# A change to a kernel

A Trainium2 kernel in raw Bass. Each change is traced through the code before it is run; then its result is given, and at the end why.

## The inputs

From the reference program:

~~~python
D_MODEL = 1024
BATCH = 1
SEQ = 1024
DEPTH = 2
EPS = 1e-6
D_MIX = D_MODEL
SSD_HEADS = 8
SSD_HEAD_DIM = 64
SSD_INNER = SSD_HEADS * SSD_HEAD_DIM
SSD_GROUPS = 2
SSD_HPG = SSD_HEADS // SSD_GROUPS
SSD_STATE = 128
SSD_CONV = 4
SSD_CHUNK = 128
SSD_XBC = SSD_INNER + 2 * SSD_GROUPS * SSD_STATE
DT_MIN = 0.001
DT_MAX = 0.1
MLA_HEADS = 4
MLA_NOPE = 64
MLA_ROPE = 32
MLA_V = 64
MLA_Q_RANK = 256
MLA_KV_RANK = 128
ROPE_THETA = 10000.0
MAX_POS_OFFSET = 1024
SWA_HEADS = 4
SWA_KV_HEADS = 2
SWA_HEAD_DIM = 64
WINDOW = 128
ATTN_BLOCK = 128
SSD_IN = SSD_INNER + SSD_XBC + SSD_HEADS
MLA_IN = MLA_Q_RANK + MLA_KV_RANK + MLA_ROPE
SWA_IN = (SWA_HEADS + 2 * SWA_KV_HEADS) * SWA_HEAD_DIM
D_IN = SSD_IN + MLA_IN + SWA_IN
D_FF = 2816
FFN_CONV = 3
kernel_name = "hybrid_ssd_mla_swa_convffn_adaln"
~~~

The reference program's inputs, by name, type and shape:

~~~text
x: float32 [1, 1024, 1024]
c: float32 [1, 1024]
positions: int32 [1, 1024]
ada_w: float32 [2, 1024, 6144]
ada_b: float32 [2, 6144]
norm1_g: float32 [2, 1024]
norm2_g: float32 [2, 1024]
w_in: float32 [2, 1024, 2472]
ssd_conv_w: float32 [2, 4, 1024]
ssd_conv_b: float32 [2, 1024]
ssd_dt_bias: float32 [2, 8]
ssd_a_log: float32 [2, 8]
ssd_d: float32 [2, 8]
ssd_norm_g: float32 [2, 512]
mla_q_norm_g: float32 [2, 256]
mla_w_uq: float32 [2, 256, 384]
mla_kv_norm_g: float32 [2, 128]
mla_w_ukv: float32 [2, 128, 512]
swa_sinks: float32 [2, 4]
w_out: float32 [2, 1024, 1024]
ffn_w_up: float32 [2, 1024, 5632]
ffn_conv_w: float32 [2, 3, 5632]
ffn_conv_b: float32 [2, 5632]
ffn_w_down: float32 [2, 2816, 1024]
final_norm_g: float32 [1024]
~~~

## The kernel

This version passes the check below. Parts that the changes do not touch are left out, as marked.

~~~python
from contextlib import ExitStack
import numpy as np
import concourse.bass as bass
from concourse import mybir
F32 = mybir.dt.float32
F32R = mybir.dt.float32r
I32 = mybir.dt.int32
ALU = mybir.AluOpType
ACT = mybir.ActivationFunctionType
AX = mybir.AxisListType
P = 128
T = 1024
D = 1024
KT = D // P
DEPTH = 2
EPS = 1e-6
HALF = 512
BLK = 128
NB = T // BLK
SSD_HEADS, SSD_INNER, SSD_XBC = 8, 512, 1024
MLA_H, MLA_NOPE, MLA_ROPE, MLA_V = 4, 64, 32, 64
MLA_QR, MLA_KVR = 256, 128
# ... lines 23 to 34 left out
MLA_SCALE = float((MLA_NOPE + MLA_ROPE) ** -0.5)
# ... lines 36 to 49 stand in the diff
     [(0, COL_DT, 8), (64, COL_KR, 32), (96, COL_KR + 16, 16), (112, COL_KR, 16)]]
# ... lines 51 to 53 left out
T_MISC, T_XBC, T_Z = 4, 8, 16
# ... lines 55 to 58 left out
R_N1, R_N2, R_ADAB, R_CW, R_CB, R_SN, R_QN, R_KN, R_END = 0, 8, 16, 64, 96, 104, 108, 110, 111
FR = 88
def build(nc, x, c, positions, ada_w, ada_b, norm1_g, norm2_g, w_in, ssd_conv_w, ssd_conv_b,
# ... lines 62 to 64 left out
    K = 1024
    base = 16512
    at = {"x": base, "h": base + 32 * K, "hl": base + 96 * K, "raw": base + 112 * K,
          "e": base + 120 * K, "f": base + 184 * K}
    def place(name, shape, dt, offset):
        return nc.alloc_sbuf_tensor_at(name, shape, dt, offset=offset)
# ... lines 71 to 77 left out
    xT = place("xT", [P, KT, T], F32, at["x"])
    hHi = place("hHi", [P, KT, T], F32R, at["h"])
    hLo = place("hLo", [P, KT, T], F32R, at["h"] + 32 * K)
    raw = [place(f"raw{s}", [P, 1024], F32, at["raw"] + 4 * K * s) for s in range(2)]
    wHi = [place(f"wHi{s}", [P, 1024], F32R, at["hl"] + 8 * K * s) for s in range(2)]
    wLo = [place(f"wLo{s}", [P, 1024], F32R, at["hl"] + 8 * K * s + 4 * K) for s in range(2)]
    nt = [place(f"nt{i}", [P, T], F32, at["f"] + 4 * K * i) for i in range(4)]
    cs = place("cs", [P, T], F32, at["f"] + 16 * K)
    E = [at["e"] + 4 * K * i for i in range(16)]
# ... lines 87 to 89 left out
    sv = place("swaV", [P, T], F32, E[3])
    misc = place("misc", [P, T], F32, E[4])
    cq = place("cq", [P, 2, T], F32, E[5])
    ckv = place("ckv", [P, T], F32, E[7])
    xbc = place("xbc", [P, 8, T], F32, E[8])
    zs = place("zs", [P, 4, T], F32, X4)
    sHi = place("swaHi", [P, 2, T], F32R, E[4])
    sLo = place("swaLo", [P, 2, T], F32R, E[6])
    mHi = place("mlaHi", [P, 2, T], F32R, E[0])
# ... lines 99 to 113 stand in the diff
    pt = [place(f"probT{i}", [P, T], F32, at["hl"] + 8 * K + 4 * K * i) for i in range(2)]
    xd = place("xdt", [P, NB, 8, 64], F32, R[0])
    xe = place("xdtEnd", [P, NB, 8, 64], F32, R[4])
    bt = [place(f"Btok{g}", [P, NB, P], F32, R[8 + g]) for g in range(2)]
    Mt = [place(f"Mt{i}", [P, 4, P], F32, R[10] + 2 * K * i) for i in range(2)]
# ... lines 119 to 124 stand in the diff
    dte = place("dte", [P, NB, 8], F32, R[14] + 1280 + 512)
    gHi = [[place(f"gHi{q}{k}", [P, T], F32R, E[4 * q + 2 * k]) for k in range(2)] for q in range(2)]
# ... lines 127 to 129 left out
    ident = small("ident", [P, P])
    band = small("band", [P, 2, P])
    caus01 = small("caus01", [P, P])
    prm = small("prm", [P, R_END + 1])
    ffp = small("ffp", [P, 2 * FR])
    mod = small("mod", [P, ADA_TILES])
    scl = small("scl", [P, 2, KT])
    cact = small("cact", [P, KT])
# ... lines 138 to 142 left out
    rst = small("rst", [P, 16])
    fng = small("fng", [P, KT])
    bank = [nc.alloc_psum_tensor(f"bank{i}", [P, 1024], F32) for i in range(4)]
    def half(pair, i):
        return bank[pair][:, HALF * i:HALF * (i + 1)]
    xtail = nc.dram_tensor("xtail", [P, 4, T], F32, kind="Internal").ap()
# ... lines 149 to 165 left out
    with ExitStack() as st:
# ... lines 167 to 169 left out
        with nc.Block() as block:
# ... lines 171 to 230 left out
            def _(dve):
# ... lines 232 to 255 left out
                for i in range(2 * KT):
                    g, k = divmod(i, KT)
                    if k == 0:
                        ins = dve.tensor_scalar(adas[g][:], adaw[i][:], cact[:, 0:1], None, ALU.mult)
                    else:
                        dve.wait_ge(s["ada_done"], i)
                        ins = dve.scalar_tensor_tensor(out=adas[g][:], in0=adaw[i][:], scalar=cact[:, k:k + 1], in1=adas[g][:],
                                                       op0=ALU.mult, op1=ALU.add)
                    ins.then_inc(s["ada_done"], 1)
# ... lines 265 to 271 stand in the diff
        misc_clear dt_abs dt_exp dt_sum dt_ln dt_ready
        mn_sq mn_sum mn_rstd mn_dve mp_full mp_q mp_kv rope_dve
# ... lines 274 to 280 stand in the diff
        def of_layer(w):
            return w[bass.ds(layer, 1)]
        w_in_l, ada_l, out_l = of_layer(w_in), of_layer(ada_w), of_layer(w_out)
# ... lines 284 to 290 left out
        def run_mlp(eng, up, finish, down):
# ... lines 292 to 309 left out
            finish(NG - 1, 0)
# ... lines 311 to 317 stand in the diff
            if u >= 4 * MLA_H:
# ... lines 319 to 337 left out
        with nc.Block() as block:
            @block.sync
            def _(sp):
# ... lines 341 to 355 left out
                def load_pack(n, kind, m):
# ... lines 357 to 359 left out
                    sem = s[f"raw_loaded{n % 2}"]
                    dst = raw[n % 2][:].rearrange("p (k m) -> p k m", k=KT)
                    if kind == "win":
                        w = w_in_l.rearrange("o (k p) m -> p (o k) m", p=P)
                        for a, b, width in WIN_COLS[m]:
                            sp.dma_start(dst[:, :, a:a + width], w[:, :, b:b + width]).then_inc(sem, 16)
                    else:
                        w = out_l.rearrange("o (k p) m -> p (o k) m", p=P)
# ... lines 368 to 374 stand in the diff
                        else:
# ... lines 376 to 393 stand in the diff
                        sp.wait_ge(s["sd_y"], NB)
                        sp.dma_start(xT[:, 4:8, :], xtail).then_inc(s["tail_loaded"], 16)
# ... lines 396 to 418 left out
                    eng.tensor_tensor(wLo[slot][:], raw[slot][:], fview(wHi[slot][:]), ALU.subtract).then_inc(s["split_lo"], 1)
# ... lines 420 to 442 left out
            @block.tensor
# ... lines 444 to 458 stand in the diff
                pe.transpose(bank[3][:, 0:R_END], nt[3][0:R_END, 0:P], ident[0:R_END, 0:R_END])
# ... lines 460 to 465 left out
                def norm_sum(i):
# ... lines 467 to 471 left out
                    for b in range(NB):
# ... lines 473 to 537 stand in the diff
                    for h in range(SWA_H):
                        r = slice(64 * (h // 2), 64 * (h // 2) + 64)
                        o = bank[i % 2][:, h * 256 + (0 if i else BLK):(h + 1) * 256]
                        last = mm(o, sq[r, h % 2, i * BLK:(i + 1) * BLK], sk[r, lo:(i + 1) * BLK], start=True, stop=True)
# ... lines 542 to 547 stand in the diff
                    for h in range(SWA_H):
# ... lines 549 to 551 left out
                    last.then_inc(s["sw_t"], 1)
# ... lines 553 to 562 stand in the diff
                                      svt[:, i - 1 + b, (h // 2) * 64:(h // 2) * 64 + 64], start=b == (0 if i else 1), stop=b == 1)
# ... lines 564 to 607 left out
                def ml_out(u):
                    i, h = divmod(u, MLA_H)
# ... lines 610 to 617 stand in the diff
                    last.then_inc(s["ml_o"], 1)
# ... lines 619 to 628 left out
                        to_features(u // 4 - 1, "ml_x", "ml_lo", "ml_y")
# ... lines 630 to 636 stand in the diff
                pe.wait_ge(s["sd_c"], 1)
                pe.wait_ge(s["ml_lo"], NB)
                mm(half(3, 1)[:, 0:64], ident[:, P - 1:P].to_broadcast([P, P]), adt[:, :, 0:8], start=True, stop=True).then_inc(s["sd_t"], 1)
# ... lines 640 to 649 left out
                for g in range(2):
                    pe.wait_ge(s["sd_xd"], 3 + g)
# ... lines 652 to 657 stand in the diff
# ... lines 658 to 666 left out
# ... lines 667 to 675 stand in the diff
                def sd_back(v):
                    ch, g = divmod(v, 2)
                    if g == 0:
                        pe.wait_ge(s["sd_h"], 1 + 2 * ch)
# ... lines 680 to 691 left out
                for v in range(2 * NB):
# ... lines 693 to 730 stand in the diff
                        j, col = m // 4, (m % 4) * P
                        if m % 4 == 0:
                            pe.wait_ge(s["split_lo"], down_pack(G) + j + 1)
# ... lines 734 to 753 left out
# ... lines 754 to 768 stand in the diff
                            pool.wait_ge(s["ada_prod"], r - j)
                            pool.wait_ge(s["ada_used"], r)
                            pool.tensor_tensor(acc, acc, w, ALU.add).then_inc(s["ada_used"], 1)
# ... lines 772 to 785 left out
# ... lines 786 to 793 stand in the diff
                        act.wait_ge(s["x_updated"], k + 1)
# ... lines 795 to 813 left out
                def silu_of(j):
                    act.wait_ge(s[f"pair_free{j % 2}"], (T_XBC + j) // 2 + 1)
                    A(xbc[:, j, :], xbc[:, j, :], ACT.Silu).then_inc(s["xbc_act"], 1)
                for n in range(N_WIN):
# ... lines 818 to 823 stand in the diff
                        dst = ([sq[:, 0, :], sq[:, 1, :], sk[:], sv[:], misc[:], cq[:, 0, :], cq[:, 1, :], ckv[:]])[m]
# ... lines 825 to 830 stand in the diff
                            A(hp[:, 1:2], hp[:, 1:2], ACT.Exp).then_inc(s["dt_exp"], 1)
                            act.wait_ge(s["dt_sum"], 1)
                            A(nt[3][0:8, :], nt[2][0:8, :], ACT.Ln).then_inc(s["dt_ln"], 1)
# ... lines 834 to 839 left out
                    else:
                        if m == T_Z:
# ... lines 842 to 864 stand in the diff
# ... lines 865 to 897 left out
                for u in range(4 * NB):
# ... lines 899 to 901 left out
# ... lines 902 to 907 stand in the diff
                A(aend[:], half(3, 1)[:, 0:64].rearrange("p (b r) -> p b r", b=NB), ACT.Copy).then_inc(s["sd_c"], 1)
                act.wait_ge(s["sd_c"], 2)
                A(dec[:], aend[:], ACT.Exp).then_inc(s["sd_c"], 1)
# ... lines 911 to 915 left out
                for v in range(2 * NB):
                    ch, g = divmod(v, 2)
# ... lines 918 to 924 left out
# ... lines 925 to 937 stand in the diff
# ... lines 938 to 965 left out
            def _(dve):
# ... lines 967 to 998 left out
                dve.tensor_tensor(mod[:, 0:ADA_FIRST], mod[:, 0:ADA_FIRST], prm[:, R_ADAB:R_ADAB + ADA_FIRST], ALU.add).then_inc(s["mod_first"], 1)
# ... lines 1000 to 1003 left out
                def dt_work():
# ... lines 1005 to 1024 left out
                    for b in range(NB):
# ... lines 1026 to 1033 stand in the diff
                    for d in (1, 2, 3):
                        if d > 1:
                            dve.wait_ge(s["conv_tap"], 2 * j + d - 1)
                        col = R_CW + (3 - d) * 8 + j
# ... lines 1038 to 1050 stand in the diff
                    ins.then_inc(s["rope_dve"], 1)
                    dve.wait_ge(s["rope_dve"], n)
                rope(dve.tensor_tensor(rt[a, :], misc[b, :], cs[b, :], ALU.mult), 1)
                rope(dve.tensor_tensor(kh[0][a, :], misc[a, :], cs[a, :], ALU.mult), 2)
                for n, h in enumerate((1, 2, 3, 0)):
# ... lines 1056 to 1062 stand in the diff
                    dve.tensor_tensor(qh[h][a, :], ps[a, :], cs[a, :], ALU.mult).then_inc(s["mp_q"], 1)
                    dve.wait_ge(s["mp_q"], 3 * h + 2)
                    dve.tensor_tensor(qh[h][a, :], qh[h][a, :], rt[a, :], ALU.add).then_inc(s["mp_q"], 1)
# ... lines 1066 to 1135 left out
                for u in range(4 * NB):
# ... lines 1137 to 1140 left out
                        ml_norm(u // 4 - 1)
# ... lines 1142 to 1151 stand in the diff
                dve.wait_ge(s["sd_c"], 2)
                dve.tensor_tensor(dte[:], aend[:], adt[:, :, 0:8], ALU.subtract).then_inc(s["sd_xe0"], 1)
                dve.memset(hst[0][:], 0.0).then_inc(s["sd_h"], 1)
# ... lines 1155 to 1176 left out
                    dve.tensor_tensor(Mt[v % 2][:], Mt[v % 2][:], cbm[v % 2][:].unsqueeze(1).to_broadcast([P, 4, P]), ALU.mult).then_inc(s["sd_M"], 1)
# ... lines 1178 to 1182 left out
                    dve.tensor_tensor(new[:], old[:], dec[:, ch, :].unsqueeze(2).to_broadcast([P, 8, 64]), ALU.mult).then_inc(s["sd_h"], 1)
                    dve.wait_ge(s["sd_h"], 2 + 2 * ch)
                    dve.wait_ge(s["sd_st"], 2 * ch + 2)
                    dve.tensor_tensor(new[:], new[:], half(ch % 2, 1).rearrange("p (h d) -> p h d", h=8), ALU.add).then_inc(s["sd_h"], 1)
# ... lines 1187 to 1193 left out
                    dve.tensor_tensor(xbc[:, 0:4, c0], xbc[:, 0:4, c0], zs[:, :, c0], ALU.mult).then_inc(s["sd_y"], 1)
                for v in range(2 * NB):
                    mix(v)
                    if v % 2:
                        if v // 2 < NB - 1:
                            next_state(v // 2)
# ... lines 1200 to 1215 stand in the diff
                    dve.wait_ge(s["pack_used"], N_OUT0 + m + 1)
                    if m == 4:
                        dve.wait_ge(s["tail_loaded"], 16)
# ... lines 1219 to 1290 left out
                    dve.tensor_tensor(nt[2][:], nt[2][:], nt[k % 2][:], ALU.add).then_inc(s["acc"], 1)
# ... lines 1292 to 1349 left out
~~~

## The check

Each version is built for the chip and then run in the instruction-level simulator with its race detector on. The run must end, and the outputs must be finite and agree with the reference within bounds. A version can fail by a data race, a semaphore race, a deadlock, NaN or inf, wrong values, a read of memory that it has not written, or a refusal by the build. The simulator fills memory that was never written with NaN and refuses most reads of bytes that still belong to an earlier tile.

## Change 1, to the kernel above

~~~diff
--- before.py
+++ after.py
@@ -36,14 +36,14 @@
 SWA_SCALE = float(SWA_D ** -0.5)
 NEG = -1.0e30
 N_WIN = 20
-ADA_SCAN = (2, 6, 12)
+ADA_AT = (1, 6, 7)
 PACKS = [("win", t) for t in range(N_WIN)] + [("out", m) for m in range(KT)]
 N_PRE = len(PACKS)
 N_OUT0 = N_PRE - KT
 WIN_AT = {PACKS[n][1]: n for n in range(N_PRE) if PACKS[n][0] == "win"}
 ADA_FIRST = 2 * KT
 ADA_TILES = 6 * KT
-ADA_PACKS = ADA_TILES
+ADA_PACKS = 4 * KT
 WIN_COLS = (
     [[(0, COL_SQ, 64), (64, COL_SQ + 128, 64)], [(0, COL_SQ + 64, 64), (64, COL_SQ + 192, 64)],
      [(0, COL_SK, 128)], [(0, COL_SV, 128)],
@@ -99,15 +99,15 @@
     mLo = place("mlaLo", [P, 2, T], F32R, E[2])
     yHi = place("ssdHi", [P, 4, T], F32R, E[12])
     yLo = place("ssdLo", [P, 4, T], F32R, E[8])
-    adaAcc = nt[0:2]
+    adaE = [place(f"adaE{k}", [P, D], F32, E[8 + k]) for k in range(KT)]
     R = [at["h"] + 4 * K * i for i in range(16)]
     qh = [place(f"mlaQ{h}", [P, T], F32, R[h]) for h in range(4)]
     kh = [place(f"mlaK{h}", [P, T], F32, R[4 + h]) for h in range(4)]
     vt = place("mlaV", [P, NB, 256], F32, R[8])
-    svt = place("swaVtok", [P, NB, P], F32, R[10])
+    svt = place("swaVtok", [P, NB, P], F32, E[3])
     rt = place("ropeTmp", [P, T], F32, R[11])
-    wuq = place("wuq", [P, 2, MLA_H, P], F32, R[12])
-    wukv = place("wukv", [P, MLA_H, P], F32, R[13])
+    wuq = place("wuq", [P, 2, MLA_H, P], F32, at["f"] + 12 * K)
+    wukv = place("wukv", [P, MLA_H, P], F32, at["f"] + 8 * K)
     otok = [place(f"otok{i}", [P, 256], F32, R[14] + K * i) for i in range(2)]
     stat = place("stat", [P, 3, 6, 4], F32, R[15])
     pr = [place(f"prob{i}", [P, T], F32, at["hl"] + 4 * K * i) for i in range(2)]
@@ -119,6 +119,7 @@
     Cs = [place(f"Cdec{i}", [P, 4, P], F32, R[11] + 2 * K * i) for i in range(2)]
     hst = [place(f"hstate{i}", [P, 8, 64], F32, R[12] + 2 * K * i) for i in range(2)]
     cbm = [place(f"cbm{i}", [P, P], F32, R[13] + 512 * i) for i in range(2)]
+    sqc = [place(f"sqc{i}", [P, 4, P], F32, R[15] + 2 * K * i) for i in range(2)]
     adt = place("adt", [P, NB, 40], F32, R[14])
     aend = place("aend", [P, NB, 8], F32, R[14] + 1280)
     dec = place("dec", [P, NB, 8], F32, R[14] + 1280 + 256)
@@ -265,7 +266,7 @@
                 dve.wait_ge(s["ada_sum"], 2)
                 dve.tensor_copy(mod[:, 0:ADA_FIRST], bank[2][:, 0:ADA_FIRST])
     names = """raw_loaded0 raw_loaded1 split_hi split_lo pack_used params_loaded uproj_loaded
-        tail_saved tail_loaded params_transposed params_copied mod_first mod_rest ada_loaded0 ada_loaded1 ada_part ada_used ada_prod dve_step act_step
+        tail_saved tail_loaded params_transposed params_copied mod_first mod_rest ada_loaded0 ada_loaded1 ada_early ada_early_loaded0 ada_early_loaded1 ada_part ada_used ada_prod dve_step act_step
         n1_sq n1_acc n1_sum n1_rstd n1_spread n1_scaled n1_hi n1_lo
         n2_sq n2_acc n2_sum n2_rstd n2_spread n2_scaled n2_hi n2_lo
         pair_free0 pair_free1 conv_base conv_tap xbc_act
@@ -274,7 +275,7 @@
         sw_vt sw_vcopied sw_s sw_m sw_n sw_e sw_t sw_ca sw_cd sw_o sw_x sw_y sw_hi sw_lo
         ml_s ml_n ml_e ml_t ml_ca ml_cd ml_o ml_x ml_y ml_hi ml_lo
         sd_xe sd_xe0 sd_t sd_c sd_xt sd_xd sd_bt sd_bc sd_cb sd_seg sd_dec sd_M sd_yd sd_eb sd_cs sd_st sd_y
-        sd_h sd_sq sd_ss sd_rstd sd_rd sd_hi sd_lo
+        sd_h sd_sq sd_ss sd_rstd sd_spread sd_rd sd_hi sd_lo
         x_updated down_full down_free0 down_free1 up_base up_tap up_silu up_mul up_hi up_lo""".split()
     with nc.Fori(0, DEPTH) as layer, ExitStack() as st:
         s = sems(st, names)
@@ -311,7 +312,7 @@
             down(NG - 2, 1, ("down", NG - 1))
             down(NG - 1, 0, None)
         def ada_at(j):
-            return half(3, 0)[:, 256 + KT * j:256 + KT * (j + 1)] if j < 3 else half(2, 0)[:, 256 + KT * (j - 3):256 + KT * (j - 2)]
+            return (half(3, 1) if j < 2 else half(3, 0))[:, 256 + KT * j:256 + KT * (j + 1)]
         def nothing(G, par):
             pass
         def copiers(u):
@@ -368,7 +369,7 @@
                         sp.dma_start(dst, w[:, :, m * P:(m + 1) * P]).then_inc(sem, 16)
                 def load_ada():
                     for r in range(ADA_PACKS):
-                        j, k = divmod(r, KT)
+                        j, k = 2 + r // KT, r % KT
                         if r < 2:
                             sp.wait_ge(s["split_hi"], N_WIN - 1 + r)
                             sp.wait_ge(s["split_lo"], N_WIN - 1 + r)
@@ -376,18 +377,27 @@
                             sp.wait_ge(s["ada_used"], r - 1)
                         w, col = (ada_l, (j + 2) * D) if j < 4 else (ada_next, (j - 4) * D)
                         sp.dma_start(raw[r % 2][:], w[:, k * P:(k + 1) * P, col:col + D].rearrange("o p m -> (o p) m")).then_inc(s[f"ada_loaded{r % 2}"], 16)
+                def load_early(j):
+                    for k in range(KT):
+                        if j:
+                            sp.wait_ge(s["ada_early"], k + 1)
+                        sp.dma_start(adaE[k][:], ada_l[:, k * P:(k + 1) * P, (j + 2) * D:(j + 3) * D].rearrange("o p m -> (o p) m")).then_inc(s[f"ada_early_loaded{j}"], 16)
                 for n, (kind, m) in enumerate(PACKS):
-                    if kind == "win" and m == T_XBC:
-                        sp.wait_ge(s["n1_lo"], KT)
-                        sp.dma_start(xtail, xT[:, 4:8, :]).then_inc(s["tail_saved"], 16)
-                    if n == N_OUT0:
-                        sp.wait_ge(s["pack_used"], N_OUT0)
+                    if kind == "win" and m in (2, 4):
+                        load_early(m // 2 - 1)
+                    if kind == "win" and m == N_WIN - 2:
+                        sp.wait_ge(s["dt_ready"], 1)
+                        sp.wait_ge(s["mn_sum"], 1)
                         for k in range(2):
                             wq = of_layer(mla_w_uq)[:, k * P:(k + 1) * P, :].rearrange("o p (h d) -> p (o h) d", h=MLA_H)
                             sp.dma_start(wuq[:, k, :, 0:96], wq).then_inc(s["uproj_loaded"], 16)
                             sp.dma_start(wuq[:, k, :, 96:112], wq[:, :, 80:96]).then_inc(s["uproj_loaded"], 16)
                             sp.dma_start(wuq[:, k, :, 112:128], wq[:, :, 64:80]).then_inc(s["uproj_loaded"], 16)
                         sp.dma_start(wukv[:], of_layer(mla_w_ukv).rearrange("o p (h d) -> p (o h) d", h=MLA_H)).then_inc(s["uproj_loaded"], 16)
+                    if kind == "win" and m == T_XBC:
+                        sp.wait_ge(s["n1_lo"], KT)
+                        sp.dma_start(xtail, xT[:, 4:8, :]).then_inc(s["tail_saved"], 16)
+                    if n == N_OUT0:
                         load_ada()
                         sp.wait_ge(s["ada_used"], ADA_PACKS)
                     if n == N_OUT0 + 2:
@@ -444,15 +454,31 @@
             def _(pe):
                 mm = pe.matmul
                 ones = caus01[:, P - 1:P]
-                def dense(pair, w_hi, w_lo, r_hi, r_lo, kts, k_ready=None):
+                def dense_step(pair, k, w_hi, w_lo, r_hi, r_lo, first, last_k):
+                    for q, (w, r) in enumerate(((w_hi, r_hi), (w_hi, r_lo), (w_lo, r_hi))):
+                        for hf in range(2):
+                            last = mm(half(pair, hf), w(k), r(k)[:, HALF * hf:HALF * (hf + 1)],
+                                      start=first and q == 0, stop=last_k and q == 2)
+                    return last
+                def dense(pair, w_hi, w_lo, r_hi, r_lo, kts):
                     for k in range(kts):
-                        if k_ready is not None:
-                            pe.wait_ge(s[k_ready], k + 1)
-                        for q, (w, r) in enumerate(((w_hi, r_hi), (w_hi, r_lo), (w_lo, r_hi))):
-                            for hf in range(2):
-                                last = mm(half(pair, hf), w(k), r(k)[:, HALF * hf:HALF * (hf + 1)],
-                                          start=k == 0 and q == 0, stop=k == kts - 1 and q == 2)
+                        last = dense_step(pair, k, w_hi, w_lo, r_hi, r_lo, k == 0, k == kts - 1)
                     return last
+                def dense_two(n0, r_hi, r_lo, ks, k_ready):
+                    for t, k in [(0, ks[0]), (0, ks[1])] + [(t, ks[i + 2 - 2 * t]) for i in range(KT - 2) for t in (0, 1)] + [(1, ks[-2]), (1, ks[-1])]:
+                        if t == 0 and k in k_ready:
+                            pe.wait_ge(s[k_ready[k][0]], k_ready[k][1])
+                        if k == ks[0]:
+                            pe.wait_ge(s["split_lo"], n0 + t + 1)
+                        last = dense_step(t, k, tile_of(t, wHi), tile_of(t, wLo), r_hi, r_lo, k == ks[0], k == ks[-1])
+                        if k == ks[-1]:
+                            last.then_inc(s["pack_used"], 1)
+                def tile_of(n, w):
+                    return lambda k: w[n % 2][:, k * P:(k + 1) * P]
+                def h_hi(k):
+                    return hHi[:, k, :]
+                def h_lo(k):
+                    return hLo[:, k, :]
                 def spread(out_, column):
                     return mm(out_, column.to_broadcast([P, P]), ident[:], start=True, stop=True)
                 pe.wait_ge(s["params_loaded"], 16 * 15)
@@ -473,65 +499,63 @@
                         last = spread(bank[2][:, b * P:(b + 1) * P], rst[:, b:b + 1])
                     last.then_inc(s[f"n{i}_spread"], 1)
                 def ada_sum(j):
-                    pe.wait_ge(s["ada_used"], KT * (j + 1))
+                    pe.wait_ge(s["ada_early" if j < 2 else "ada_used"], KT * (j % 2 + 1 if j < 2 else j - 1))
                     for m in range(KT):
-                        last = mm(ada_at(j)[:, m:m + 1], adaAcc[j % 2][:, m * P:(m + 1) * P],
+                        last = mm(ada_at(j)[:, m:m + 1], nt[(2 if j < 2 else 0) + j % 2][:, m * P:(m + 1) * P],
                                   caus01[:, P - 1:P], start=True, stop=True)
                     last.then_inc(s["ada_part"], 1)
-                def tile_of(n, w):
-                    return lambda k: w[n % 2][:, k * P:(k + 1) * P]
                 norm_sum(1)
-                for n, (kind, m) in enumerate(PACKS[:N_OUT0]):
-                    pe.wait_ge(s["split_lo"], n + 1)
-                    if m >= 2:
-                        pe.wait_ge(s[f"pair_free{m % 2}"], m // 2)
-                    dense(m % 2, tile_of(n, wHi), tile_of(n, wLo), lambda k: hHi[:, k, :], lambda k: hLo[:, k, :],
-                          KT, "n1_lo" if m == 0 else None).then_inc(s["pack_used"], 1)
+                dense_two(0, h_hi, h_lo, range(KT), {k: ("n1_lo", k + 1) for k in range(KT)})
+                for m in range(2, N_WIN):
+                    pe.wait_ge(s["split_lo"], m + 1)
+                    pe.wait_ge(s[f"pair_free{m % 2}"], m // 2)
+                    dense(m % 2, tile_of(m, wHi), tile_of(m, wLo), h_hi, h_lo, KT).then_inc(s["pack_used"], 1)
+                    if m == 4:
+                        pe.wait_ge(s["params_copied"], 4)
+                        ada_sum(0)
+                        ada_sum(1)
+                    if m == 13:
+                        pe.wait_ge(s["mn_sq"], 3)
+                        for b in range(NB):
+                            for k in range(2):
+                                mm(half(2, 0)[:, b:b + 1], nt[k][:, b * P:(b + 1) * P], ones, start=k == 0, stop=k == 1)
+                            last = mm(half(2, 0)[:, NB + b:NB + b + 1], nt[2][:, b * P:(b + 1) * P], ones, start=True, stop=True)
+                        last.then_inc(s["mn_sum"], 1)
+                    if m == 15:
+                        pe.wait_ge(s["mod_rest"], 1)
+                        pe.wait_ge(s["mn_rstd"], 3)
+                        for b in range(2 * NB):
+                            last = spread(bank[2 + b // NB][:, (b % NB) * P:(b % NB + 1) * P], rst[:, b:b + 1])
+                        last.then_inc(s["mn_sum"], 1)
+                    if m == 17:
+                        pe.wait_ge(s["mn_dve"], 3)
+                        for b in range(NB):
+                            last = pe.transpose(bank[3][:, b * P:(b + 1) * P], sv[:, b * P:(b + 1) * P], ident[:])
+                        last.then_inc(s["sw_vt"], 1)
                 pe.wait_ge(s["pair_free0"], 10)
                 pe.wait_ge(s["pair_free1"], 10)
-                pe.wait_ge(s["mn_sq"], 2)
-                for b in range(NB):
-                    for k in range(2):
-                        mm(half(0, 0)[:, b:b + 1], nt[k][:, b * P:(b + 1) * P], ones, start=k == 0, stop=k == 1)
-                pe.wait_ge(s["mn_sq"], 3)
-                for b in range(NB):
-                    last = mm(half(0, 0)[:, NB + b:NB + b + 1], nt[2][:, b * P:(b + 1) * P], ones, start=True, stop=True)
-                last.then_inc(s["mn_sum"], 1)
-                pe.wait_ge(s["mn_rstd"], 3)
-                for b in range(2 * NB):
-                    last = spread(bank[1 + b // NB][:, (b % NB) * P:(b % NB + 1) * P], rst[:, b:b + 1])
-                last.then_inc(s["mn_sum"], 1)
-                pe.wait_ge(s["params_copied"], 4)
-                for b in range(NB):
-                    last = pe.transpose(bank[3][:, b * P:(b + 1) * P], sv[:, b * P:(b + 1) * P], ident[:])
-                last.then_inc(s["sw_vt"], 1)
                 pe.wait_ge(s["uproj_loaded"], 16 * 7)
-                pe.wait_ge(s["mn_dve"], 2)
+                pe.wait_ge(s["sw_vcopied"], 1)
                 for h in range(MLA_H):
-                    if h >= 2:
-                        pe.wait_ge(s["mp_q"], 3 * (h - 1))
-                        pe.wait_ge(s["mp_kv"], h - 1)
                     for hf in range(2):
                         for k in range(2):
-                            last = mm(half(h % 2, hf), wuq[:, k, h, :], cq[:, k, HALF * hf:HALF * (hf + 1)], start=k == 0, stop=k == 1)
+                            last = mm(half(h, hf), wuq[:, k, h, :], cq[:, k, HALF * hf:HALF * (hf + 1)], start=k == 0, stop=k == 1)
                     last.then_inc(s["mp_full"], 1)
-                pe.wait_ge(s["mn_dve"], 3)
                 for h in range(MLA_H):
-                    pe.wait_ge(s["mp_kv"], 3 + h)
-                    if h < 2:
-                        pe.wait_ge(s["mp_q"], 3 * (3 + h))
+                    pe.wait_ge(s["mp_kv"], h + 1)
+                    pe.wait_ge(s["mp_q"], 3 * (h + 1))
                     for hf in range(2):
-                        last = mm(bank[h % 2][0:64, HALF * hf:HALF * (hf + 1)], wukv[:, h, 0:64], ckv[:, HALF * hf:HALF * (hf + 1)], start=True, stop=True)
+                        last = mm(bank[h][0:64, HALF * hf:HALF * (hf + 1)], wukv[:, h, 0:64], ckv[:, HALF * hf:HALF * (hf + 1)], start=True, stop=True)
                     last.then_inc(s["mp_full"], 1)
                 for u in range(2):
                     pe.wait_ge(s["mp_kv"], 7 + u)
                     for b in range(4 * u, 4 * u + 4):
-                        last = mm(bank[u][:, (b % 4) * 256:(b % 4 + 1) * 256], ckv[:, b * P:(b + 1) * P], wukv[:, :, 64:128],
+                        last = mm(bank[2 + u][:, (b % 4) * 256:(b % 4 + 1) * 256], ckv[:, b * P:(b + 1) * P], wukv[:, :, 64:128],
                                   start=True, stop=True)
                     last.then_inc(s["mp_full"], 1)
                 def sw_scores(i):
                     if i < 2:
-                        pe.wait_ge(s["mp_kv"], 9 + i)
+                        pe.wait_ge(s["mp_kv"], 5 + i)
                     else:
                         pe.wait_ge(s["sw_m"], i - 1)
                     lo = max(i - 1, 0) * BLK
@@ -542,6 +566,8 @@
                     last.then_inc(s["sw_s"], 1)
                 def sw_transposes(i):
                     pe.wait_ge(s["sw_e"], i + 1)
+                    if i == 0:
+                        pe.wait_ge(s["mp_kv"], 10)
                     if i >= 1:
                         pe.wait_ge(s["sw_ca"], i)
                         pe.wait_ge(s["sw_cd"], i)
@@ -553,10 +579,10 @@
                 def sw_out(i):
                     pe.wait_ge(s["sw_ca"], i + 1)
                     pe.wait_ge(s["sw_cd"], i + 1)
-                    if i == 0:
-                        pe.wait_ge(s["sw_vcopied"], 1)
-                    else:
+                    if i >= 1:
                         pe.wait_ge(s["sw_x"], i)
+                    if i == 4:
+                        ada_sum(2)
                     for h in range(SWA_H):
                         for b in range(0 if i else 1, 2):
                             last = mm(half(3, 0)[:, h * 64:(h + 1) * 64], pt[i % 2][:, (2 * h + b) * P:(2 * h + b + 1) * P],
@@ -610,8 +636,8 @@
                     copies_done(pe, u)
                     if h == 0:
                         pe.wait_ge(s["ml_x" if i else "sw_x"], i if i else NB)
-                        if i in (0, 4, 6):
-                            ada_sum((0, 4, 6).index(i))
+                        if i in ADA_AT:
+                            ada_sum(3 + ADA_AT.index(i))
                     for b in range(i + 1):
                         last = mm(half(3, 0)[:, h * 64:(h + 1) * 64], pt[u % 2][:, b * P:(b + 1) * P],
                                   vt[:, b, h * 64:(h + 1) * 64], start=b == 0, stop=b == i)
@@ -630,7 +656,7 @@
                 ml_out(4 * NB - 1)
                 to_features(NB - 1, "ml_x", "ml_lo", "ml_y")
                 pe.wait_ge(s["dt_ready"], 1)
-                pe.wait_ge(s["mod_rest"], 1)
+                pe.wait_ge(s["mod_rest"], 3)
                 for b in range(NB):
                     last = pe.transpose(half(3, 0)[:, b * 40:(b + 1) * 40], cs[0:40, b * P:(b + 1) * P], ident[0:40, 0:40])
                 last.then_inc(s["sd_t"], 1)
@@ -652,6 +678,12 @@
                     for b in range(NB):
                         last = pe.transpose(bank[g][:, b * P:(b + 1) * P], xbc[:, 4 + g, b * P:(b + 1) * P], ident[:])
                     last.then_inc(s["sd_xt"], 1)
+                def square_sums(ch):
+                    pe.wait_ge(s["sd_sq"], ch + 1)
+                    for g in range(2):
+                        for k in range(2):
+                            last = mm(half(2, 1)[:, 256 + NB * g + ch:257 + NB * g + ch], sqc[ch % 2][:, 2 * g + k, :], ones, start=k == 0, stop=k == 1)
+                    last.then_inc(s["sd_ss"], 1)
                 def sd_front(v):
                     ch, g = divmod(v, 2)
                     c0 = slice(ch * BLK, (ch + 1) * BLK)
@@ -667,9 +699,11 @@
                     last.then_inc(s["sd_bc"], 1)
                     if v >= 2:
                         pe.wait_ge(s["sd_M"], v - 1)
-                    if v in ADA_SCAN:
-                        ada_sum(3 + ADA_SCAN.index(v))
+                    if v % 2 and ch >= 4:
+                        square_sums(ch - 4)
                     mm(half(2, v % 2)[:, 0:P], xbc[:, 4 + g, c0], xbc[:, 6 + g, c0], start=True, stop=True).then_inc(s["sd_cb"], 1)
+                    if ch == NB - 1:
+                        return
                     if g == 0 and ch >= 2:
                         pe.wait_ge(s["sd_h"], 2 * ch - 1)
                     mm(half(ch % 2, 1)[:, g * 256:(g + 1) * 256], bt[g][:, ch, :], xe[:, ch, 4 * g:4 * g + 4, :], start=True, stop=True).then_inc(s["sd_st"], 1)
@@ -693,38 +727,32 @@
                     sd_back(v)
                     if v + 2 < 2 * NB:
                         sd_front(v + 2)
-                for g in range(2):
-                    pe.wait_ge(s["sd_sq"], 2 * g + 2)
-                    for b in range(NB):
-                        for k in range(2):
-                            last = mm(half(2, 1)[:, 256 + NB * g + b:257 + NB * g + b], nt[2 * g + k][:, b * P:(b + 1) * P], ones,
-                                      start=k == 0, stop=k == 1)
-                last.then_inc(s["sd_ss"], 1)
+                pe.wait_ge(s["sd_M"], 2 * NB)
+                for ch in range(NB - 4, NB):
+                    square_sums(ch)
+                y_hi = [yHi[:, j, :] for j in range(4)] + [mHi[:, j, :] for j in range(2)] + [sHi[:, j, :] for j in range(2)]
+                y_lo = [yLo[:, j, :] for j in range(4)] + [mLo[:, j, :] for j in range(2)] + [sLo[:, j, :] for j in range(2)]
                 pe.wait_ge(s["sd_rstd"], 2)
                 for b in range(2 * NB):
-                    last = spread(bank[b // NB][:, (b % NB) * P:(b % NB + 1) * P], rst[:, b:b + 1])
-                last.then_inc(s["sd_ss"], 1)
-                y_hi = [yHi[:, j, :] for j in range(4)] + [mHi[:, j, :] for j in range(2)] + [sHi[:, j, :] for j in range(2)]
-                y_lo = [yLo[:, j, :] for j in range(4)] + [mLo[:, j, :] for j in range(2)] + [sLo[:, j, :] for j in range(2)]
-                for m in range(KT):
+                    last = spread(bank[2 + b // NB][:, (b % NB) * P:(b % NB + 1) * P], rst[:, b:b + 1])
+                last.then_inc(s["sd_spread"], 1)
+                pe.wait_ge(s["sd_h"], 2 * NB - 1)
+                dense_two(N_OUT0, lambda k: y_hi[k], lambda k: y_lo[k], [4, 5, 6, 7, 0, 1, 2, 3], {k: ("sd_lo", k + 1) for k in range(4)})
+                for m in range(2, KT):
                     n = N_OUT0 + m
                     pe.wait_ge(s["split_lo"], n + 1)
-                    if m == 0:
-                        pe.wait_ge(s["sd_lo"], 4)
-                    if m >= 2:
-                        pe.wait_ge(s["x_updated"], m - 1)
+                    pe.wait_ge(s["x_updated"], m - 1)
                     dense(m % 2, tile_of(n, wHi), tile_of(n, wLo), lambda k: y_hi[k], lambda k: y_lo[k], KT).then_inc(s["pack_used"], 1)
                 pe.wait_ge(s["x_updated"], KT)
                 norm_sum(2)
                 def up(G, par, nxt):
                     first = type(G) is int and G == 0
-                    for j in range(4):
+                    if first:
+                        dense_two(N_PRE, h_hi, h_lo, range(KT), {k: ("n2_lo", k + 1) for k in range(KT)})
+                    for j in range(2 if first else 0, 4):
                         pe.wait_ge(s["split_lo"], up_pack(G) + j + 1)
-                        if not (first and j < 2):
-                            pe.wait_ge(s["up_tap"], 8 * G + 2 * j - 2)
-                        dense(j % 2, lambda k: wHi[j % 2][:, k * P:(k + 1) * P], lambda k: wLo[j % 2][:, k * P:(k + 1) * P],
-                              lambda k: hHi[:, k, :], lambda k: hLo[:, k, :], KT,
-                              "n2_lo" if first and j == 0 else None).then_inc(s["pack_used"], 1)
+                        pe.wait_ge(s["up_tap"], 8 * G + 2 * j - 2)
+                        dense(j % 2, tile_of(j, wHi), tile_of(j, wLo), h_hi, h_lo, KT).then_inc(s["pack_used"], 1)
                 def down(G, par, nxt):
                     pe.wait_ge(s["up_lo"], 2 * G + 2)
                     for m in range(KT):
@@ -754,15 +782,15 @@
             @block.gpsimd
             def _(pool):
                 def ada_products():
-                    pool.wait_ge(s["mn_dve"], 3)
+                    pool.wait_ge(s["mn_sum"], 1)
                     for r in range(ADA_PACKS):
                         j, k = divmod(r, KT)
-                        acc, w = adaAcc[j % 2][:], raw[r % 2][:]
+                        acc, w = nt[j % 2][:], raw[r % 2][:]
                         pool.wait_ge(s[f"ada_loaded{r % 2}"], 16 * (r // 2 + 1))
                         ck = cact[:, k:k + 1].to_broadcast([P, D])
                         if k == 0:
                             if j >= 2:
-                                pool.wait_ge(s["ada_part"], j - 1)
+                                pool.wait_ge(s["ada_part"], j + 1)
                             pool.tensor_tensor(acc, w, ck, ALU.mult).then_inc(s["ada_used"], 1)
                         else:
                             pool.tensor_tensor(w, w, ck, ALU.mult).then_inc(s["ada_prod"], 1)
@@ -786,8 +814,8 @@
             @block.scalar
             def _(act):
                 A = act.activation
-                def root(sums, dst, n, sum_sem, sem):
-                    act.wait_ge(s[sum_sem], 1)
+                def root(sums, dst, n, sum_sem, sem, count=1):
+                    act.wait_ge(s[sum_sem], count)
                     A(dst, sums, ACT.Sqrt, bias=eps[:], scale=1.0 / n).then_inc(s[sem], 1)
                 def norm_squares(i, k):
                     if i == 2:
@@ -818,6 +846,16 @@
                     if n + 2 < N_WIN:
                         split_pre(act, n + 2)
                     m = n
+                    if m == 12:
+                        act.wait_ge(s["dt_ready"], 1)
+                        for k, src in enumerate((cq[:, 0, :], cq[:, 1, :], ckv[:])):
+                            A(nt[k][:], src, ACT.Square).then_inc(s["mn_sq"], 1)
+                    if m == 15:
+                        root(half(2, 0)[:, 0:NB], rst[:, 0:NB], MLA_QR, "mn_sum", "mn_rstd")
+                        root(half(2, 0)[:, NB:2 * NB], rst[:, NB:2 * NB], MLA_KVR, "mn_sum", "mn_rstd")
+                    if m == 19:
+                        act.wait_ge(s["sw_vt"], 1)
+                        A(svt[:], bank[3][:].rearrange("p (b d) -> p b d", b=NB), ACT.Copy).then_inc(s["sw_vcopied"], 1)
                     act.wait_ge(s["pack_used"], n + 1)
                     ps, free = bank[m % 2][:], s[f"pair_free{m % 2}"]
                     if m < T_XBC:
@@ -825,6 +863,7 @@
                         A(dst, ps, ACT.Copy).then_inc(free, 1)
                         if m == T_MISC + 1:
                             act.wait_ge(s["pair_free0"], 3)
+                            act.wait_ge(s["ada_part"], 2)
                             A(nt[0][0:8, :], misc[0:8, :], ACT.Abs, bias=hp[:, 0:1]).then_inc(s["dt_abs"], 1)
                             act.wait_ge(s["dt_abs"], 1)
                             A(nt[1][0:8, :], nt[0][0:8, :], ACT.Exp, scale=-1.0).then_inc(s["dt_exp"], 1)
@@ -842,23 +881,15 @@
                             silu_of(7)
                             act.wait_ge(s["tail_saved"], 16)
                         A(zs[:, m - T_Z, :], ps, ACT.Silu).then_inc(free, 1)
-                act.wait_ge(s["dt_ready"], 1)
-                for k, src in enumerate((cq[:, 0, :], cq[:, 1, :], ckv[:])):
-                    act.wait_ge(s[f"pair_free{(5 + k) % 2}"], (5 + k) // 2 + 1)
-                    A(nt[k][:], src, ACT.Square).then_inc(s["mn_sq"], 1)
-                root(half(0, 0)[:, 0:NB], rst[:, 0:NB], MLA_QR, "mn_sum", "mn_rstd")
-                root(half(0, 0)[:, NB:2 * NB], rst[:, NB:2 * NB], MLA_KVR, "mn_sum", "mn_rstd")
-                act.wait_ge(s["sw_vt"], 1)
-                A(svt[:], bank[3][:].rearrange("p (b d) -> p b d", b=NB), ACT.Copy).then_inc(s["sw_vcopied"], 1)
                 for h in range(MLA_H):
                     act.wait_ge(s["mp_full"], h + 1)
-                    A(qh[h][0:64, :], bank[h % 2][0:64, :], ACT.Copy).then_inc(s["mp_kv"], 1)
+                    A(qh[h][0:64, :], bank[h][0:64, :], ACT.Copy).then_inc(s["mp_kv"], 1)
                 for h in range(MLA_H):
                     act.wait_ge(s["mp_full"], 5 + h)
-                    A(kh[h][0:64, :], bank[h % 2][0:64, :], ACT.Copy).then_inc(s["mp_kv"], 1)
+                    A(kh[h][0:64, :], bank[h][0:64, :], ACT.Copy).then_inc(s["mp_kv"], 1)
                 for u in range(2):
                     act.wait_ge(s["mp_full"], 9 + u)
-                    A(vt[:, 4 * u:4 * u + 4, :], bank[u][:].rearrange("p (b d) -> p b d", b=4), ACT.Copy).then_inc(s["mp_kv"], 1)
+                    A(vt[:, 4 * u:4 * u + 4, :], bank[2 + u][:].rearrange("p (b d) -> p b d", b=4), ACT.Copy).then_inc(s["mp_kv"], 1)
                 def y_hi(i, y_sem, hi_sem, dst):
                     act.wait_ge(s[y_sem], i + 1)
                     A(dst[:, :, i * BLK:(i + 1) * BLK], half(3, 1)[:, 0:256].rearrange("p (k t) -> p k t", k=2), ACT.Copy).then_inc(s[hi_sem], 1)
@@ -902,6 +933,11 @@
                     if u % 4 == 3 and u > 4:
                         y_hi(u // 4 - 1, "ml_y", "ml_hi", mHi)
                 y_hi(NB - 1, "ml_y", "ml_hi", mHi)
+                def chunk_square(ch):
+                    act.wait_ge(s["sd_y"], ch + 1)
+                    if ch >= 2:
+                        act.wait_ge(s["sd_ss"], ch - 1)
+                    A(sqc[ch % 2][:], xbc[:, 0:4, ch * BLK:(ch + 1) * BLK], ACT.Square).then_inc(s["sd_sq"], 1)
                 act.wait_ge(s["sd_t"], 1)
                 A(adt[:], half(3, 0)[:, 0:320].rearrange("p (b r) -> p b r", b=NB), ACT.Copy).then_inc(s["sd_c"], 1)
                 act.wait_ge(s["sd_t"], 2)
@@ -925,13 +961,13 @@
                     A(Cs[v % 2][:], half(v % 2, 0).rearrange("p (q l) -> p q l", q=4), ACT.Exp).then_inc(s["sd_eb"], 1)
                     act.wait_ge(s["sd_seg"], v + 1)
                     A(Mt[v % 2][:], Mt[v % 2][:], ACT.Exp, scale=-1.0).then_inc(s["sd_dec"], 1)
-                act.wait_ge(s["sd_y"], NB)
-                act.wait_ge(s["ada_part"], 6)
+                    if g and ch >= 2:
+                        chunk_square(ch - 2)
                 for n in range(2):
                     split_pre(act, N_OUT0 + n)
-                for j in range(4):
-                    A(nt[j][:], xbc[:, j, :], ACT.Square).then_inc(s["sd_sq"], 1)
-                root(half(2, 1)[:, 256:256 + 2 * NB], rst[:], SSD_INNER // 2, "sd_ss", "sd_rstd")
+                for ch in (NB - 2, NB - 1):
+                    chunk_square(ch)
+                root(half(2, 1)[:, 256:256 + 2 * NB], rst[:], SSD_INNER // 2, "sd_ss", "sd_rstd", NB)
                 for j in range(4):
                     act.wait_ge(s["sd_rd"], j + 1)
                     A(yHi[:, j, :], xbc[:, j, :], ACT.Copy).then_inc(s["sd_hi"], 1)
@@ -1026,8 +1062,25 @@
                         c0 = slice(b * BLK, (b + 1) * BLK)
                         last = dve.tensor_tensor_scan(cs[0:8, c0], n0[:, c0], n1[:, c0], 0.0, ALU.mult, ALU.add)
                     last.then_inc(s["dt_ready"], 1)
+                for r in range(2 * KT):
+                    j, k = divmod(r, KT)
+                    acc = nt[2 + j]
+                    if k == 0:
+                        dve.wait_ge(s[f"ada_early_loaded{j}"], 16 * KT)
+                        ins = dve.tensor_scalar(acc[:], adaE[k][:], cact[:, 0:1], None, ALU.mult)
+                    else:
+                        dve.wait_ge(s["ada_early"], r)
+                        ins = dve.scalar_tensor_tensor(out=acc[:], in0=adaE[k][:], scalar=cact[:, k:k + 1], in1=acc[:],
+                                                       op0=ALU.mult, op1=ALU.add)
+                    ins.then_inc(s["ada_early"], 1)
+                dve.wait_ge(s["ada_part"], 2)
+                dve.tensor_tensor(mod[:, 2 * KT:4 * KT], half(3, 1)[:, 256:256 + 2 * KT], prm[:, R_ADAB + 2 * KT:R_ADAB + 4 * KT],
+                                  ALU.add).then_inc(s["mod_rest"], 1)
                 dt_work()
                 for j in range(8):
+                    if j == 7:
+                        dve.wait_ge(s["mn_rstd"], 2)
+                        dve.reciprocal(rst[:], rst[:]).then_inc(s["mn_rstd"], 1)
                     m = T_XBC + j
                     ps = bank[m % 2]
                     dve.wait_ge(s["conv_base"], j + 1)
@@ -1038,13 +1091,11 @@
                         ins = dve.scalar_tensor_tensor(out=xbc[:, j, d:T], in0=ps[:, 0:T - d], scalar=prm[:, col:col + 1],
                                                        in1=xbc[:, j, d:T], op0=ALU.mult, op1=ALU.add)
                         ins.then_inc(s["conv_tap"] if d < 3 else s[f"pair_free{m % 2}"], 1)
-                dve.wait_ge(s["mn_rstd"], 2)
-                dve.reciprocal(rst[:], rst[:]).then_inc(s["mn_rstd"], 1)
                 dve.wait_ge(s["mn_sum"], 2)
                 for k in range(2):
-                    dve.scalar_tensor_tensor(out=cq[:, k, :], in0=cq[:, k, :], scalar=prm[:, R_QN + k:R_QN + k + 1], in1=bank[1][:],
+                    dve.scalar_tensor_tensor(out=cq[:, k, :], in0=cq[:, k, :], scalar=prm[:, R_QN + k:R_QN + k + 1], in1=bank[2][:],
                                              op0=ALU.mult, op1=ALU.mult).then_inc(s["mn_dve"], 1)
-                dve.scalar_tensor_tensor(out=ckv[:], in0=ckv[:], scalar=prm[:, R_KN:R_KN + 1], in1=bank[2][:],
+                dve.scalar_tensor_tensor(out=ckv[:], in0=ckv[:], scalar=prm[:, R_KN:R_KN + 1], in1=bank[3][:],
                                          op0=ALU.mult, op1=ALU.mult).then_inc(s["mn_dve"], 1)
                 a, b = slice(64, 96), slice(96, 128)
                 def rope(ins, n):
@@ -1056,7 +1107,7 @@
                     rope(dve.tensor_tensor(kh[h][a, :], kh[0][a, :], rt[a, :], ALU.add), 3 + n)
                 for h in range(MLA_H):
                     dve.wait_ge(s["mp_full"], h + 1)
-                    ps = bank[h % 2]
+                    ps = bank[h]
                     if h:
                         dve.wait_ge(s["mp_q"], 3 * h)
                     dve.tensor_tensor(rt[a, :], ps[b, :], cs[b, :], ALU.mult).then_inc(s["mp_q"], 1)
@@ -1142,10 +1193,11 @@
                     if u % 4 == 3 and u > 4:
                         y_lo(u // 4 - 1, "ml_hi", "ml_lo", mHi, mLo)
                 ml_norm(NB - 1)
-                dve.wait_ge(s["ada_part"], 3)
-                dve.tensor_tensor(mod[:, 2 * KT:5 * KT], half(3, 0)[:, 256:256 + 3 * KT], prm[:, R_ADAB + 2 * KT:R_ADAB + 5 * KT],
+                dve.wait_ge(s["ada_part"], 6)
+                dve.tensor_tensor(mod[:, 4 * KT:6 * KT], half(3, 0)[:, 256 + 2 * KT:256 + 4 * KT], prm[:, R_ADAB + 4 * KT:R_ADAB + 6 * KT],
                                   ALU.add).then_inc(s["mod_rest"], 1)
-                dve.wait_ge(s["mod_rest"], 1)
+                dve.tensor_copy(mod[:, 0:2 * KT], half(3, 0)[:, 256 + 4 * KT:256 + 6 * KT]).then_inc(s["mod_rest"], 1)
+                dve.wait_ge(s["mod_rest"], 3)
                 link(dve.scalar_tensor_tensor(out=scl[:, 1, :], in0=mod[:, 4 * KT:5 * KT], scalar=1.0, in1=prm[:, R_N2:R_N2 + KT],
                                               op0=ALU.add, op1=ALU.mult))
                 y_lo(NB - 1, "ml_hi", "ml_lo", mHi, mLo)
@@ -1200,16 +1252,15 @@
                         if v > 1:
                             chunk_out(v // 2 - 1)
                 chunk_out(NB - 1)
-                dve.wait_ge(s["ada_part"], 6)
-                dve.tensor_tensor(mod[:, 5 * KT:6 * KT], half(2, 0)[:, 256:256 + KT], prm[:, R_ADAB + 5 * KT:R_ADAB + 6 * KT],
-                                  ALU.add).then_inc(s["mod_rest"], 1)
-                dve.tensor_copy(mod[:, 0:2 * KT], half(2, 0)[:, 256 + KT:256 + 3 * KT]).then_inc(s["mod_rest"], 1)
                 inverse(rst[:], "sd_rstd")
-                dve.wait_ge(s["sd_ss"], 2)
+                dve.wait_ge(s["sd_spread"], 1)
+                def ssd_scaled(j):
+                    dve.scalar_tensor_tensor(out=xbc[:, j, :], in0=xbc[:, j, :], scalar=prm[:, R_SN + j:R_SN + j + 1],
+                                             in1=bank[2 + j // 2][:], op0=ALU.mult, op1=ALU.mult).then_inc(s["sd_rd"], 1)
+                ssd_scaled(0)
                 for j in range(4):
-                    dve.scalar_tensor_tensor(out=xbc[:, j, :], in0=xbc[:, j, :], scalar=prm[:, R_SN + j:R_SN + j + 1],
-                                             in1=bank[j // 2][:], op0=ALU.mult, op1=ALU.mult).then_inc(s["sd_rd"], 1)
-                for j in range(4):
+                    if j < 3:
+                        ssd_scaled(j + 1)
                     dve.wait_ge(s["sd_hi"], j + 1)
                     dve.tensor_tensor(yLo[:, j, :], xbc[:, j, :], fview(yHi[:, j, :]), ALU.subtract).then_inc(s["sd_lo"], 1)
                 for m in range(KT):
~~~

### Trace

1. The hunks in order.
- Constants: `ADA_SCAN` becomes `ADA_AT`, and `ADA_PACKS` goes from 48 to 32.
- Placement: `adaE[k]` goes on E[8..15]; `svt` moves from R[10] to E[3], `wuq` to f+12K (nt[3]), `wukv` to f+8K (nt[2]). `sqc` is new on R[15]. `qh`, `kh`, `vt` and `rt` keep their R slots.
- Names: `ada_early*` and `sd_spread` are added.
- `ada_at`: sums 0-1 go to half(3,1), 2-5 to half(3,0).
- SP: `load_early` at packs 2 and 4; up-projection loads at pack 18.
- PE: `dense_two`; MLA norm sums after m=13, spreads after m=15, V transposes after m=17; four-bank up-projections; per-chunk square sums.
- Pool: ada products on nt[0..1].
- ACT: squares at m=12, roots at 15, `svt` copy at 19; `chunk_square`.
- DVE: early ada products before `dt_work`, reciprocal at conv j=7, mod_rest split in three, spread reads from banks 2-3, interleaved `ssd_scaled`.

2. Early ada. `load_early(0)` fills adaE[0..7]; DVE waits `16 * KT` = 128 before k=0. `load_early(1)` waits `ada_early >= k + 1` before refilling slot k, so slot 0 waits 1 and slot 7 waits 8. PE's `ada_sum(0)` waits 8 and `ada_sum(1)` waits 16. Could xbc's first write at m=8 hit live adaE bytes? ACT at m=5 executes `act.wait_ge(s["ada_part"], 2)`, after all 16 DVE products. The same wait protects nt[2] and nt[3] before the dt chain. Closed.

3. ada indices. `load_ada` has j = 2..5. `ada_sum(j)` for j ≥ 2 waits KT*(j-1) = 8, 16, 24, 32, on nt[0], nt[1], nt[0], nt[1]. Pool's local j=2 waits `ada_part >= 3`, so sum 2 has read nt[0]; local j=3 waits 4 for nt[1]. DVE reads columns 272:288 for mod[32:48] and 288:304 for mod[0:16] after `ada_part >= 6`. `ada_sum(2)` in `sw_out(4)` follows `sw_x >= 4`, so bank half(3,0) has no DVE reader then. PE rewrites half(3,0) in the SSD part only after `mod_rest >= 3`. Closed.

4. Squares at m=12. The removed ACT waits covered cq and ckv at m=5..7. Does something replace them? PE before m=8 and m=9 waits `pair_free0 >= 4` and `pair_free1 >= 4`, which are m=6 and m=7 released; ACT at m=11 has waited `pack_used >= 12`. Ordered. `dt_ready` frees nt[0..2].

5. Deadlock around 12 to 19. SP at pack 18 waits `dt_ready` and `mn_sum >= 1`; PE produces the sum after pack 13, already loaded. ACT's roots at m=15 precede `conv_base` 8, and DVE's reciprocal at j=7 waits for two roots only. PE after m=15 has already incremented `pack_used` to 16, so conv j=7 can proceed. No cycle appears.

6. `wuq` and `wukv` overwrite nt[3] and nt[2]. The dt chain has ended by `dt_ready`, and nt[2]'s ckv squares were read by `mn_sum` 1. `svt` on E[3] overwrites `sv` after `sw_vt`, which is legitimate; `mLo` covers E[3] later, but `ml_out(0)` waits `sw_x >= NB`, after `sw_out(7)` read `svt`. Closed.

7. The bytes still in R. R[i] = at["h"] + 4K*i, so R[0..7] is hHi k=0..7 and R[8..15] is hLo k=0..7. Which engine writes R before the last input-projection matmul (m=19)? `qh` by ACT waits `mp_full`, which PE emits after all dense work: safe. `vt` likewise. The DVE rope remains:
`dve.wait_ge(s["mn_sum"], 2)`, then three scalings into cq and ckv with `mn_dve`, then
`rope(dve.tensor_tensor(rt[a, :], misc[b, :], cs[b, :], ALU.mult), 1)` and
`rope(dve.tensor_tensor(kh[0][a, :], misc[a, :], cs[a, :], ALU.mult), 2)`.
`rt` is R[11], offset 44K, which is hLo k=3. `kh[0]` is R[4], which is hHi k=4. Both on partitions 64-95.

8. Is that write ordered after PE's reads? Formerly `mn_sum` 2 followed all 20 tiles on PE, after `pair_free0 >= 10` and `pair_free1 >= 10`. Now PE increments `mn_sum` to 2 inside the loop under `if m == 15`, and m=16, 17, 18, 19 still run `dense(m % 2, tile_of(m, wHi), tile_of(m, wLo), h_hi, h_lo, KT)`, reading hLo[:,3,:] and hHi[:,4,:] on all 128 partitions.

9. Does another wait hold DVE? `rope` waits only `rope_dve`, its own semaphore. conv j=7 waits `conv_base >= 8`, which needs `pack_used >= 16` and no more. `mn_dve` is incremented by DVE. The `mp_full` wait stands after the rope lines for k. The other direction: PE waits `mn_dve >= 3` only after m=17's matmuls, and DVE writes `rt` after that increment, so m=18's reads are not ordered against `rt` either. Tiles 16 to 19 have no edge with these writes in either direction. The overview page of the Trainium skill says the engines run in parallel and synchronize only through semaphores; here none exists.

10. Consequence. DVE reaches the first rope op soon after the spreads, while PE has at least two full tiles left. m=18 and m=19, the last z tiles, can take rope values as h. The other `kh[h]` writes, R[5..7], are exposed the same way. The values are finite, and the race report precedes any comparison.

11. The remaining places, briefly. `chunk_square` reuses `sqc[ch % 2]` after `sd_ss >= ch - 1`; `square_sums(ch)` waits `sd_sq >= ch + 1`, and the columns 256+8g+ch stay beyond the cb columns 0:128. The last-chunk `return` in `sd_front` skips unused state sums for v=14 and 15; `next_state` stops at chunk 6. `dense_two` has both tiles visit all eight ks, with start at ks[0] and stop at ks[-1] on separate pairs; readiness is waited at t=0, which visits each k earlier than t=1. No second certain fault is found there.

12. Weighing. The early-ada and semaphore counts hold. The unordered DVE writes to R[11] and R[4] against PE's reads of hLo and hHi in tiles 16-19 exist on every schedule, since no semaphore chain links them, and they are met in the first layer. The forecast is a data race in SBUF.

Verdict before the run: it fails with a data race (chance of passing: 5 in 100).

### Result

The version failed with a data race.

~~~text
RaceCondition: Single-core race (core 0)
READ(hLo_51) without proper synchronization with prior op WRITE(ropeTmp_95) which is DVE instruction #128, but this READ is only synchronized with DVE instructions through #121.
Prior Instruction I-8510 : DVE TensorTensor out=[dt.float32@ropeTmp_95_set+65536:[[1024, 32], [1, 1024]]] in=[dt.float32@misc_66_set+98304:[[1024, 32], [1, 1024]], dt.float32@cs_62_set+98304:[[1024, 32], [1, 1024]]] op=AluOpType.mult  update:S[rope_dve]++1
Current Instruction I-2334 :  PE Matmult out=[dt.float32@bank0_set:[[1024, 128], [1, 512]]] in=[dt.float32r@hLo_51_set+3072:[[8192, 128], [1, 512]], dt.float32r@wHi0_54_set+384:[[1024, 128], [1, 128]]] start_tensor_calc=False stop_tensor_calc=False tile_size=(128, 128) tile_position=(0, 0) 
~~~

## Trying a fix

Steps 7 to 9 found this fault. The message's WRITE is the first rope op, DVE instruction #128, into `ropeTmp_95`. Its READ is a PE matmul of `hLo_51` at +3072, k=3, synchronized with DVE only through #121. The repair here is to hold the first rope op until tile 19's matmuls complete, covering `kh` as well.

~~~diff
--- before.py
+++ after.py
@@ -1102,4 +1102,5 @@
                     ins.then_inc(s["rope_dve"], 1)
                     dve.wait_ge(s["rope_dve"], n)
+                dve.wait_ge(s["pack_used"], N_WIN)
                 rope(dve.tensor_tensor(rt[a, :], misc[b, :], cs[b, :], ALU.mult), 1)
                 rope(dve.tensor_tensor(kh[0][a, :], misc[a, :], cs[a, :], ALU.mult), 2)
~~~

`pack_used` reaches 20 on the last matmul of tile 19, so every read of `hHi` and `hLo` precedes the first write to `rt` or `kh`. PE needs only `mn_dve` 3 after tile 17, which DVE gives before the new wait, so no cycle appears. Later increments come from PE, ordered after the counted ones. The early spreads and loads stay in place. The main risk is another fault, in the rearranged banks or left-out lines, hidden by this early stop. Chance of passing: 83 in 100.

The patched version passed the check.

The pass confirms that the added wait leaves no reported race on `rt` or `kh` and brings no deadlock; the patched version was not run on a chip. The patch cures the fault. It gives up any overlap of the key rope ops with tiles 16 to 19 and keeps the rest of the change, whose hunks no run tested alone.

## Why change 1 failed

Accesses by two engines to the same bytes, at least one of them a write, need proper synchronization, as the message puts it; inside one block, as here, that is a semaphore chain, in line with the overview page of the Trainium skill, by which the engines synchronize only through semaphores. Before the change the chain was `mn_sum` 2 itself: PE raised it after all 20 input-projection tiles, so the DVE wait on it also covered the last reads of `hHi` and `hLo`. A chip could give wrong values too: that page calls unsynced concurrent access to the same memory a real hazard, and later tiles could multiply rope values (not run).

The trace in hindsight. Step 8 decided it, with the overlap from step 7: `mn_sum` reaches 2 under `if m == 15` while four tiles still read `hLo` and `hHi`. The reported pair is the step 7 pair for `rt`. The `kh[0]` overlap on `R[4]` and the `R[5..7]` overlaps in step 10 are not named by the message; the `pack_used` wait of the patched version stands before those writes as well. Steps 5 and 9 lean on left-out lines for where `conv_base` is raised. The trace named no second fault, and the pass of the patched version, which keeps the rest of the change, fits its closings in steps 2 to 6 and 11.

To carry over. When a producer's signal moves earlier in a matmul loop, check every consumer write that follows the wait for buffers placed over operands the loop's remaining tiles still read.
